# A change to a kernel

A Trainium2 kernel in raw Bass. Each change is traced through the code before it is run; then its result is given, and at the end why.

## The inputs

From the reference program:

~~~python
D_MODEL = 2048
BATCH = 1
SEQ = 256
DEPTH = 1
HEAD_DIM = 64
N_Q_HEADS = 16
N_KV_HEADS = 4
ATTN_WIDTH = N_Q_HEADS * HEAD_DIM
KV_WIDTH = N_KV_HEADS * HEAD_DIM
WINDOW = 128
BLOCK = 128
RWKV_HEAD = 64
N_RWKV_HEADS = 16
RWKV_WIDTH = N_RWKV_HEADS * RWKV_HEAD
DECAY_LORA = 64
AAA_LORA = 64
MV_LORA = 32
GATE_LORA = 160
RWKV_GN_EPS = 64e-5
ATTN_COLS = ATTN_WIDTH + 2 * KV_WIDTH
SHIFT_WIDTH = 3 * RWKV_WIDTH + DECAY_LORA + AAA_LORA + GATE_LORA
IN_WIDTH = ATTN_COLS + SHIFT_WIDTH + 2 * D_MODEL
N_GROUPS = 4
EXPERTS_PER_GROUP = 8
N_EXPERTS = N_GROUPS * EXPERTS_PER_GROUP
TOP_K = 2
EXPERT_HIDDEN = D_MODEL // 4
MOE_BLOCK = 128
NORM_EPS = 1e-5
kernel_name = "hybrid_swa_rwkv7_hmoe"
~~~

The reference program's inputs, by name, type and shape:

~~~text
x: float32 [1, 256, 2048]
attn_norm_w: float32 [1, 2048]
w_in: float32 [1, 2048, 8992]
shift_mix: float32 [1, 3360]
attn_sinks: float32 [1, 16]
rwkv_w0: float32 [1, 1024]
rwkv_w_up: float32 [1, 64, 1024]
rwkv_a0: float32 [1, 1024]
rwkv_a_up: float32 [1, 64, 1024]
rwkv_g_up: float32 [1, 160, 1024]
rwkv_k_k: float32 [1, 1024]
rwkv_k_a: float32 [1, 1024]
rwkv_r_k: float32 [1, 16, 64]
rwkv_ln_w: float32 [1, 1024]
rwkv_ln_b: float32 [1, 1024]
vres_down: float32 [0, 2048, 32]
vres_mix: float32 [0, 32]
vres_up: float32 [0, 32, 1024]
vres_v0: float32 [0, 1024]
w_branch_a: float32 [1, 1024, 2048]
w_branch_b: float32 [1, 1024, 2048]
w_out: float32 [1, 2048, 2048]
ffn_norm_w: float32 [1, 2048]
router_group_w: float32 [1, 2048, 4]
router_group_b: float32 [1, 4]
router_expert_w: float32 [1, 2048, 32]
router_expert_b: float32 [1, 32]
expert_w_gate: float32 [1, 32, 2048, 512]
expert_w_up: float32 [1, 32, 2048, 512]
expert_w_down: float32 [1, 32, 512, 2048]
final_norm_w: float32 [2048]
~~~

## The kernel

This version passes the check below. Parts that the changes do not touch are left out, as marked.

~~~python
import concourse.bass as bass
from concourse import mybir
from contextlib import ExitStack
F32 = mybir.dt.float32
I32 = mybir.dt.int32
ALU = mybir.AluOpType
ACT = mybir.ActivationFunctionType
AX = mybir.AxisListType
P = 128
TOK = 256
TT = TOK // P
D = 2048
KT = D // P
HD = 64
QH, KVH = 16, 4
RW = 1024
RCT = RW // P
HALVES = 2
HJ = RCT // HALVES
LORA = 64
GLORA = 160
NEXP, NGRP, EPG = 32, 4, 8
HID = 512
GE = 4
CAP = 32
GROUPS = NEXP // GE
ATTN_W, KV_W = QH * HD, KVH * HD
Z0 = ATTN_W + 2 * KV_W
LORA0 = Z0 + 3 * RW
LORA_W = 2 * LORA + GLORA
GA0 = LORA0 + LORA_W
GB0 = GA0 + D
NORM_EPS = 1e-5
GN_EPS = 64e-5
DECAY_C = -0.6065306597126334
BIG = 1e30
SLOT = 4096
RING = 4
VEC_ROWS = (("anorm", 16), ("mix", 27), ("k_k", 8), ("k_a", 8), ("r_k", 8), ("a0", 8),
            ("ln_w", 8), ("ln_b", 8))
VEC = {}
# ... lines 42 to 45 left out
NVEC = _at
CONST_COLS = (("ident", 128), ("tri", 256), ("upper", 128), ("ones", 128), ("blk", 128), ("mU", 64), ("mUi", 64),
              ("lvlT", 384), ("m1L", 64), ("eye", 64), ("dist", 256), ("iota", 32))
CC = {}
# ... lines 50 to 53 left out
NCONST = _at
# ... lines 55 to 61 left out
    def put(name, a):
        out[:, CC[name]:CC[name] + a.shape[1]] = a
# ... lines 64 to 71 left out
    lv = [(t < x) & (t // (2 * b) == x // (2 * b)) & (t // b != x // b) for b in (1, 2, 4, 8, 16, 32)]
# ... lines 73 to 79 left out
    def __init__(self, sem):
        self.sem, self.n, self.base = sem, 0, 0
    def on(self, ins):
        ins.then_inc(self.sem, 1)
        self.n += 1
    def last(self, eng):
        eng.wait_ge(self.sem, self.base + self.n)
    def enter(self, i, per):
        self.start, self.per = self.n, per
        self.base, self.n = self.start + i * per, 0
    def leave(self, count):
        assert self.n == self.per, (self.n, self.per)
        self.base, self.n = 0, self.start + count * self.per
def hybrid_layer(nc, a, out):
    with ExitStack() as ctx:
        def sb(name, shape, dt=F32):
            return ctx.enter_context(nc.sbuf_tensor(name, shape, dt))
        sems = {}
        def S(name):
            if name not in sems:
                sems[name] = ctx.enter_context(nc.semaphore(name))
            return sems[name]
        ring = sb("ring", [P, RING, SLOT])
        arena = sb("arena", [P, 17152 + 15360])
# ... lines 104 to 120 left out
        ps = ctx.enter_context(nc.psum_tensor("ps", [P, 8, 512], F32))
        def C(name, n=None, at=0):
            w = dict(CONST_COLS)[name]
            return cst[:, CC[name] + at:CC[name] + at + (n or w)]
        def vec(name, i=0, n=1):
            if name == "fnorm":
                return fnorm[:, i:i + n]
            return vecT[:, VEC[name] + i:VEC[name] + i + n]
        def A(at, n):
            return arena[:, at:at + n]
        def rep(ap, n):
            return ap.unsqueeze(2).to_broadcast([ap.shape[0], ap.shape[1], n])
        def tile16(ap):
            return ap.unsqueeze(1).to_broadcast([P, 16, 64])
        HT, ZB, LZ0, LW0, AT0, T0 = 0, 4096, 10240, 11008, 15104, 17152
# ... lines 136 to 141 left out
        def U(i, n=1):
            return A(T0 + 1024 * i, 1024 * n)
# ... lines 144 to 159 left out
        XS = A(4096, 2048).rearrange("p (k s) -> p k s", k=KT)
        YS = A(6144, 2048)
        SG = A(8192, 512)
        HIDB = A(8704, 512)
        HIDT = A(9216, 512).rearrange("p (k s) -> p k s", k=4)
        OH = A(9728, 256)
        OHW = A(9984, 256)
        CTB = A(10240, 256)
        FW = A(10496, 2048)
        fSG, fHID, fHT = A(4096, 1024), A(5120, 1024), A(6144, 1024)
        gtmp = rs[:, 0:1024].rearrange("p (b n) -> p b n", b=2)
        gate_d = nc.dram_tensor("gate_spill", [P, TT, 2 * D], F32, kind="Internal").ap()
        w_in = a["w_in"][0]
        block = ctx.enter_context(nc.Block())
        def cols(c0, half, w):
            return w_in[:, c0:c0 + w].rearrange("(k p) n -> p k n", p=P)[:, 8 * half:8 * half + 8, :]
        def slot(n, w=512):
            return ring[:, n % RING, 0:8 * w].rearrange("p (k n) -> p k n", k=8)
        NZ = 2
        NQ = NZ + 12
        NG = NQ + 6
        NM = NG + 16
        NO = NM + 8
        NE = NO + 8
        PER_G = 24
        @block.sync
        def _(sp):
            def load(n, dst, src, turn=0, per=0):
                if per or n >= RING:
                    sp.wait_ge(S("chunk_used"), turn * per + (n - RING + 1))
                sp.dma_start(dst, src).then_inc(S(f"slot_full{n % RING}"), 16)
# ... lines 191 to 213 left out
            with sp.Fori(0, GROUPS) as g:
                first = sp.snap(g * GE)
                for c in range(16):
# ... lines 217 to 219 left out
                    dst = ring[:, n % RING, :].rearrange("p (j n) -> p j n", j=GE)
                    src = (eu if c % 2 else eg)[:, bass.ds(first, GE), 2 * HID * k:2 * HID * (k + 1)]
                    sp.dma_start(dst, src).then_inc(S(f"slot_full{n % RING}"), 16)
                for c in range(8):
# ... lines 224 to 231 left out
            with sp.If(over > 0):
                sp.wait_ge(S("chunk_used"), NE + PER_G * GROUPS)
                with sp.Fori(0, NEXP) as e:
                    sp.wait_ge(S("fb_dn_ps"), e * 2 + 1)
                    for s in range(4):
                        w = (eg if s < 2 else eu)[:, bass.ds(e, 1), SLOT * (s % 2):SLOT * (s % 2) + SLOT]
                        sp.dma_start(ring[:, s, :], w.rearrange("p e n -> p (e n)")).then_inc(S("fb_up_in"), 16)
                    sp.wait_ge(S("fb_up_used"), e + 1)
                    for s in range(2):
                        w = ed[:, bass.ds(e, 1), 2 * s:2 * s + 2, :]
                        sp.dma_start(ring[:, s, :].rearrange("p (k n) -> p k n", k=2),
                                     w.rearrange("p e k n -> p (e k) n")).then_inc(S("fb_down_in"), 16)
                sp.nop()
            for t in range(TT):
                sp.wait_ge(S("fin"), t + 1)
                sp.dma_start(out[0].rearrange("(a p) d -> p a d", p=P)[:, t, :], fout[:, t, :]).then_inc(S("stored"), 16)
            sp.wait_ge(S("stored"), 16 * TT)
        @block.gpsimd
        def _(pool):
            pool.memset(vrow[:, :], 0.0).then_inc(S("vrow_zero"), 1)
            pool.wait_ge(S("const_in"), 16)
            for hh in range(HALVES):
                pool.wait_ge(S("lt_done"), hh + 1)
                for lv in range(1, 6):
                    if lv > 1:
                        pool.wait_ge(S("v1_ps"), 5 * hh + lv - 1)
                    pool.tensor_tensor(U(6).rearrange("p (g x) -> p g x", g=16),
                                       U(8).rearrange("p (g x) -> p g x", g=16),
                                       tile16(C("lvlT", 64, 64 * lv)), ALU.mult).then_inc(S("ltm_done"), 1)
        @block.tensor
        def _(pe):
            mm = nc.tensor.matmul
            def full(n, turn=0, per=0):
                pe.wait_ge(S(f"slot_full{n % RING}"), turn * (16 * per // RING) + 16 * (n // RING + 1))
            def tp(o, i):
                return nc.tensor.transpose(o, i, C("ident")[0:i.shape[0], 0:i.shape[0]])
            def transposes(src, ev):
                for g in range(8):
                    t, kq = divmod(g, 4)
                    for q in range(4):
                        k = 4 * kq + q
                        last = tp(ps[:, g, 128 * q:128 * q + 128], src[:, t, 128 * k:128 * k + 128])
                    last.then_inc(S(ev), 1)
            pe.wait_ge(S("const_in"), 16)
            pe.wait_ge(S("vec_in"), 16 * 11)
            tp(ps[:, 0, 0:NVEC], vrow[0:NVEC, :]).then_inc(S("vt_ps"), 1)
            pe.wait_ge(S("vt_done"), 1)
# ... lines 279 to 319 left out
            for h in range(2):
                n = NQ + 4 + h
                full(n)
                for c in range(4):
                    for k in range(8):
                        kk = 8 * h + k
                        st, en = h == 0 and k == 0, h == 1 and k == 7
                        if c < 2:
                            last = mm(ps[:, c, 0:TOK], slot(n)[:, k, 128 * c:128 * c + 128], hT[:, kk, :],
                                      start=st, stop=en)
                        else:
                            last = mm(ps[:, c, 0:KV_W], hT[:, kk, 128 * (c - 2):128 * (c - 2) + 128],
                                      slot(n)[:, k, KV_W:2 * KV_W], start=st, stop=en)
# ... lines 333 to 336 left out
            def gate_half():
                m = gate_part[0]
                gate_part[0] += 1
                b, t, h = m // 4, m // 2 % 2, m % 2
                if h == 0 and m:
                    pe.wait_ge(S("gate_out"), m // 2)
                full(NG + 2 * b + h)
                for k in range(8):
                    last = mm(ps[:, 7, :], hT[:, 8 * h + k, 128 * t:128 * t + 128], slot(NG + 2 * b + h)[:, k, :],
                              start=h == 0 and k == 0, stop=h == 1 and k == 7)
                if t:
                    last.then_inc(S("chunk_used"), 1)
                elif h:
                    last.then_inc(S("gate_ps"), 1)
# ... lines 351 to 354 left out
            for u in range(4):
# ... lines 356 to 358 left out
                for j in range(4):
                    for hp in range(2):
                        r = slice(64 * hp, 64 * hp + 64)
                        last = mm(sc[:, 4 * hp + j, 0:128 * (n + 1)], qT[r, 4 * hg + j, 128 * n:128 * n + 128],
                                  kTa[r, hg, 0:128 * (n + 1)], start=True, stop=True)
                last.then_inc(S("sc_ps"), 1)
                gate_half()
                pe.wait_ge(S("pr_done"), u + 1)
                for kb in range(n + 1):
                    for h in range(8):
                        last = tp(pt[kb][:, h, :], probs[:, h, 128 * kb:128 * kb + 128])
                last.then_inc(S("pt_ps"), 1)
                gate_half()
                pe.wait_ge(S("pt_done"), (1, 2, 4, 6)[u])
                for h in range(8):
                    hp, j = divmod(h, 4)
                    kv = 2 * hg + hp
                    o = ps[64 * (j % 2):64 * (j % 2) + 64, 0, 128 * (2 * hp + j // 2):128 * (2 * hp + j // 2) + 128]
                    for kb in range(n + 1):
                        last = mm(o, vA[:, kb, 64 * kv:64 * kv + 64], probsT[:, kb, h, :], start=kb == 0, stop=kb == n)
                last.then_inc(S("pv_ps"), 1)
            def blk(ap, hp, ci, j, w=64):
                o = w * (8 * hp + 4 * ci + j)
                return ap[:, o:o + w]
            pairs = [(cp, hp, ci, j) for ci in range(2) for j in range(4) for hp in range(2) for cp in range(2)]
            pe.wait_ge(S("lora_done"), 3)
            pe.wait_ge(S("small_in"), 16 * 7)
            for hh in range(HALVES):
                AR = U(0, 2).rearrange("p (j w t) -> p j w t", j=HJ, w=2)
                BT = U(2).rearrange("p (j t) -> p j t", j=HJ)
                KTT = U(3).rearrange("p (j t) -> p j t", j=HJ)
                MVA = U(4, 2)
                UA = U(12, 2)
                if hh:
                    pe.wait_ge(S("y_done"), hh)
                else:
                    pe.wait_ge(S("pv_done"), 4)
                hc = 512 * hh
                for t in range(TT):
                    mm(ps[:, t, :], lz[0:64, 0, 128 * t:128 * t + 128], wua[0:64, hc:hc + 512], start=True, stop=False)
                    last = mm(ps[:, t, :], C("ones")[0:1, :], w0row[0:1, hc:hc + 512], start=False, stop=True)
                last.then_inc(S("wl_ps"), 1)
                for j in range(HJ):
                    last = mm(ps[:, 2 + j // 2, 256 * (j % 2):256 * (j % 2) + 256],
                              wua[64:128, hc + 128 * j:hc + 128 * j + 128], lz[64:128, 0, :], start=True, stop=True)
                last.then_inc(S("a_ps"), 1)
                gate_half()
# ... lines 406 to 413 left out
                for b in range(2):
                    last = mm(ps[:, 1 + b, :], C("blk"), U(7)[:, 512 * b:512 * b + 512], start=True, stop=True)
                last.then_inc(S("ks_ps"), 1)
                gate_half()
# ... lines 418 to 425 left out
                for b in range(2):
                    last = mm(ps[:, 4 + b, :], C("blk"), U(12)[:, 512 * b:512 * b + 512], start=True, stop=True)
                last.then_inc(S("bon_ps"), 1)
                gate_half()
                gate_half()
                def tk(ap, c):
                    return ap[:, 64 * c:64 * c + 64]
                pe.wait_ge(S("arbk"), hh + 1)
                pe.wait_ge(S("vt2_done"), hh + 1)
                pe.wait_ge(S("bon_done"), hh + 1)
                for cp, hp, ci, j in pairs:
                    r, q, c = slice(64 * hp, 64 * hp + 64), slice(64 * cp, 64 * cp + 64), 2 * ci + cp
                    last = mm(ps[q, hp, 256 * ci + 64 * j:256 * ci + 64 * j + 64], tk(AR[r, j, 0, :], c), tk(BT[r, j, :], c),
                              start=True, stop=True)
                last.then_inc(S("l_ps"), 1)
                for cp, hp, ci, j in pairs:
                    r, q, c = slice(64 * hp, 64 * hp + 64), slice(64 * cp, 64 * cp + 64), 2 * ci + cp
                    last = mm(ps[q, 2 + 2 * hp + ci, 128 * j:128 * j + 128], tk(BT[r, j, :], c),
                              AR[r, j, :, 64 * c:64 * c + 64], start=True, stop=True)
# ... lines 445 to 447 left out
                pe.wait_ge(S("lt_done"), hh + 1)
                for cp, hp, ci, j in pairs:
                    r, q, c = slice(64 * hp, 64 * hp + 64), slice(64 * cp, 64 * cp + 64), 2 * ci + cp
                    last = mm(ps[q, 2 * hp + ci, 128 * j:128 * j + 128], tk(KTT[r, j, :], c),
                              AR[r, j, :, 64 * c:64 * c + 64], start=True, stop=True)
                last.then_inc(S("mt_ps"), 1)
                for ci in range(2):
                    for j in range(HJ):
                        last = tp(ps[:, 4 + ci, 128 * j:128 * j + 128], AR[:, j, 0, 128 * ci:128 * ci + 128])
                last.then_inc(S("at_ps"), 1)
                pe.wait_ge(S("mt_done"), hh + 1)
                for ci in range(2):
                    for j in range(HJ):
                        last = tp(ps[:, ci, 128 * j:128 * j + 128], BT[:, j, 128 * ci:128 * ci + 128])
                last.then_inc(S("bt_ps"), 1)
                for cp, hp, ci, j in pairs:
                    q = slice(64 * cp, 64 * cp + 64)
                    last = mm(ps[q, 2 + hp, 256 * ci + 64 * j:256 * ci + 64 * j + 64], blk(U(10), hp, ci, j)[q],
                              blk(U(7), hp, ci, j)[q], start=True, stop=True)
                last.then_inc(S("mv_ps"), 1)
                pe.wait_ge(S("at_done"), hh + 1)
                for ci in range(2):
                    for j in range(HJ):
                        last = tp(ps[:, 4 + ci, 128 * j:128 * j + 128], KTT[:, j, 128 * ci:128 * ci + 128])
                last.then_inc(S("kt_ps"), 1)
                pe.wait_ge(S("bt_done"), hh + 1)
                for lv in range(1, 6):
                    pe.wait_ge(S("xi_done"), 6 * hh + lv)
                    pe.wait_ge(S("ltm_done"), 5 * hh + lv)
                    for cp, hp, ci, j in pairs:
                        q = slice(64 * cp, 64 * cp + 64)
                        last = mm(ps[q, hp, 256 * ci + 64 * j:256 * ci + 64 * j + 64], blk(U(6), hp, ci, j)[q],
                                  blk(U(12), hp, ci, j)[q], start=True, stop=True)
                    last.then_inc(S("v1_ps"), 1)
                    if lv in (2, 4):
                        gate_half()
                    pe.wait_ge(S("v1_done"), 5 * hh + lv)
                    if lv == 1:
                        pe.wait_ge(S("mv_done"), hh + 1)
                        pe.wait_ge(S("kt_done"), hh + 1)
                    for cp, hp, ci, j in pairs:
                        q = slice(64 * cp, 64 * cp + 64)
                        o = slice(256 * ci + 64 * j, 256 * ci + 64 * j + 64)
                        if lv < 5:
                            mm(ps[q, 2 + hp, o], blk(U(13), hp, ci, j)[q], blk(U(14), hp, ci, j)[q],
                               start=True, stop=True)
                        last = mm(ps[q, 4 + hp, o], blk(U(14), hp, ci, j)[q], blk(U(13), hp, ci, j)[q],
                                  start=True, stop=True)
                    last.then_inc(S("w_ps"), 1)
                pe.wait_ge(S("xi_done"), 6 * hh + 6)
                for cp, hp, ci, j in pairs:
                    q = slice(64 * cp, 64 * cp + 64)
                    last = mm(ps[q, 2 + 2 * hp + ci, 128 * j:128 * j + 128], blk(U(13), hp, ci, j)[q],
                              blk(MVA, hp, ci, j, 128)[q], start=True, stop=True)
                last.then_inc(S("ua_ps"), 1)
                pe.wait_ge(S("ua_done"), hh + 1)
                def nU(hp, ci, j):
                    return blk(UA, hp, ci, j, 128)[:, 0:64]
                def nA(hp, ci, j):
                    return blk(UA, hp, ci, j, 128)[:, 64:128]
                for cp, hp, ci, j in pairs:
                    q, r, o = slice(64 * cp, 64 * cp + 64), slice(64 * hp, 64 * hp + 64), slice(256 * ci + 64 * j, 256 * ci + 64 * j + 64)
                    last = mm(ps[r, cp, o], nA(hp, ci, j)[q], blk(U(9), hp, ci, j)[q], start=True, stop=True)
                last.then_inc(S("rb_ps"), 1)
                for cp, hp, ci, j in pairs:
                    q, r, o = slice(64 * cp, 64 * cp + 64), slice(64 * hp, 64 * hp + 64), slice(256 * ci + 64 * j, 256 * ci + 64 * j + 64)
                    last = mm(ps[r, 2 + cp, o], nA(hp, ci, j)[q], blk(U(2), hp, ci, j)[q], start=True, stop=True)
                last.then_inc(S("g_ps"), 1)
                for cp, hp, ci, j in pairs:
                    q, r, o = slice(64 * cp, 64 * cp + 64), slice(64 * hp, 64 * hp + 64), slice(256 * ci + 64 * j, 256 * ci + 64 * j + 64)
                    mm(ps[r, 4 + cp, o], blk(U(3), hp, ci, j)[q], blk(U(7), hp, ci, j)[q], start=True, stop=False)
                    last = mm(ps[r, 4 + cp, o], blk(U(2), hp, ci, j)[q], nU(hp, ci, j)[q], start=False, stop=True)
                last.then_inc(S("f_ps"), 1)
                gate_half()
                pe.wait_ge(S("rb_done"), hh + 1)
                for cp, hp, ci, j in pairs:
                    q, o = slice(64 * cp, 64 * cp + 64), slice(256 * ci + 64 * j, 256 * ci + 64 * j + 64)
                    mm(ps[q, hp, o], blk(U(11), hp, ci, j)[q], blk(U(7), hp, ci, j)[q], start=True, stop=False)
                    last = mm(ps[q, hp, o], blk(U(9), hp, ci, j)[q], nU(hp, ci, j)[q], start=False, stop=True)
                last.then_inc(S("y0_ps"), 1)
                pe.wait_ge(S("g_done"), hh + 1)
                pe.wait_ge(S("f_done"), hh + 1)
                def state(c, hp, j):
                    s = U(14)[:, 0:256] if c == 1 else U(6)[:, 256 * (c - 2):256 * (c - 2) + 256]
                    return s[64 * hp:64 * hp + 64, 64 * j:64 * j + 64]
                for c in (1, 2):
# ... lines 534 to 536 left out
                    for j in range(HJ):
                        for hp in range(2):
                            r = slice(64 * hp, 64 * hp + 64)
                            o = 512 * cp + 256 * ci + 64 * j
                            last = mm(ps[r, 6, 256 * (c - 1) + 64 * j:256 * (c - 1) + 64 * j + 64], U(10)[r, o:o + 64], state(c, hp, j),
# ... lines 542 to 546 left out
                for c in (1, 2, 3):
                    ci, cp = divmod(c, 2)
                    for j in range(HJ):
                        for hp in range(2):
                            r = slice(64 * hp, 64 * hp + 64)
                            last = mm(ps[64 * cp:64 * cp + 64, 2 + hp, 256 * ci + 64 * j:256 * ci + 64 * j + 64],
                                      tk(AR[r, j, 1, :], c), state(c, hp, j), start=True, stop=True)
# ... lines 554 to 601 left out
            AM = rs[:, 0:64].rearrange("p (a e) -> p a e", a=TT)
# ... lines 603 to 610 left out
                def take(b):
                    pe.wait_ge(S(f"b{b}_free"), g * 7 + (uses[b] + 1))
                    uses[b] += 1
# ... lines 614 to 694 left out
        def _(act):
# ... lines 696 to 702 left out
            def rows(name, src, at=0, n=None):
                r = VEC[name] + at
                act.dma_start(vrow[r:r + n, 0:src.shape[-1]], src).then_inc(S("vec_in"), 16)
# ... lines 706 to 723 left out
            act.dma_start(rbias[:, 4:36], a["router_expert_b"][0].partition_broadcast(P)).then_inc(S("rb_in"), 16)
            def squares(src, dst, ev):
                for t in range(TT):
                    f(dst[:, t, :], src[:, t, :], ACT.Square, accum_out=rstd[:, t:t + 1]).then_inc(S(ev), 1)
            for t in range(TT):
                act.wait_ge(S(f"x_in{t}"), 16)
# ... lines 730 to 734 left out
            for t, m in enumerate((128, 128, 32)):
                act.wait_ge(*((S("z_ps"), t + 1) if t < 2 else (S("chunk_used"), NZ)))
                f(lz[0:m, t, :], ps[0:m, 4 + t, 0:TOK], ACT.Copy, scale=omm[0:m, t:t + 1]).then_inc(S("za_done"), 1)
            with act.Fori(0, 3) as i:
                for c in range(8):
                    b, q = divmod(c, 4)
                    if q < 3:
                        act.wait_ge(S("z_ps"), i * 6 + (2 + 3 * b + q + 1))
                    else:
                        act.wait_ge(S("chunk_used"), i * 4 + (NZ + 2 * b + 2))
                    f(zT[:, bass.ds(i * 8 + c, 1), :].rearrange("p a t -> p (a t)"), ps[:, c, 0:TOK], ACT.Copy,
                      scale=omm[:, bass.ds(i * 8 + 3 + c, 1)]).then_inc(S("za_done"), 1)
            act.wait_ge(S("z_done"), 3)
# ... lines 748 to 750 left out
            for c in range(12):
                b, q = divmod(c, 4)
                act.wait_ge(*((S("qkv_ps"), 3 * b + q + 1) if q < 3 else (S("chunk_used"), NQ + 2 * b + 2)))
                if c < 8:
                    f(qT[:, c, :], ps[:, c, 0:TOK], ACT.Copy, scale=HD ** -0.5).then_inc(S("qkv_done"), 1)
                elif c < 10:
                    f(kTa[:, c - 8, :], ps[:, c - 8, 0:TOK], ACT.Copy).then_inc(S("qkv_done"), 1)
                else:
                    f(vA[:, c - 10, :], ps[:, c - 8, 0:KV_W], ACT.Copy).then_inc(S("qkv_done"), 1)
            gate_tile = [0]
            def gate_out():
                q = gate_tile[0]
                gate_tile[0] += 1
                b, t = divmod(q, 2)
                act.wait_ge(*((S("chunk_used"), NG + 2 * b + 2) if t else (S("gate_ps"), b + 1)))
                if q >= 2:
                    act.wait_ge(S(f"gate_stored{t}"), 16 * b)
                f(gtmp[:, t, :], ps[:, 7, :], ACT.Sigmoid).then_inc(S("gate_out"), 1)
                act.wait_ge(S("gate_out"), q + 1)
                act.dma_start(gate_d[:, t, 512 * b:512 * b + 512], gtmp[:, t, :]).then_inc(S(f"gate_stored{t}"), 16)
            for u in range(4):
# ... lines 772 to 777 left out
                for kb in range(n + 1):
                    f(probsT[:, kb, :, :], ps[:, 4 - 2 * kb:6 - 2 * kb, :].rearrange("p b (h q) -> p (b h) q", h=4),
                      ACT.Copy).then_inc(S("pt_done"), 1)
                act.wait_ge(S("pv_ps"), u + 1)
                f(attnT[:, 4 * hg:4 * hg + 4, 128 * n:128 * n + 128], ps[:, 0, :].rearrange("p (c q) -> p c q", c=4),
                  ACT.Copy).then_inc(S("pv_done"), 1)
                gate_out()
            for hh in range(HALVES):
# ... lines 786 to 802 left out
                f(U(11).rearrange("p (b n) -> p b n", b=2), ps[:, 1:3, :], ACT.Sqrt).then_inc(S("nrm_done"), 1)
                gate_out()
                def byhead(dst, banks, ev):
                    f(dst, ps[:, banks:banks + 2, :].rearrange("p b (j h x) -> p (b j) h x", j=4, h=2), ACT.Copy)\
                        .then_inc(S(ev), 1)
                def blocks(ap, w):
                    return ap.rearrange("p (h g x) -> p g h x", h=2, g=8, x=w)
                act.wait_ge(S("vtr_ps"), hh + 1)
                byhead(blocks(U(7), 64), 2, "vt2_done")
                gate_out()
                gate_out()
                act.wait_ge(S("at_ps"), hh + 1)
                byhead(blocks(U(4, 2), 128)[:, :, :, 64:128], 4, "at_done")
                act.wait_ge(S("bt_ps"), hh + 1)
                byhead(blocks(U(2), 64), 0, "bt_done")
                act.wait_ge(S("kt_ps"), hh + 1)
                byhead(blocks(U(3), 64), 4, "kt_done")
                act.wait_ge(S("mv_ps"), hh + 1)
                f(U(4, 2).rearrange("p (g x) -> p g x", g=16)[:, :, 0:64],
                  ps[:, 2:4, :].rearrange("p b (g x) -> p (b g) x", g=8), ACT.Copy).then_inc(S("mv_done"), 1)
                for lv in range(1, 6):
                    act.wait_ge(S("v1_ps"), 5 * hh + lv)
                    f(U(14).rearrange("p (b n) -> p b n", b=2), ps[:, 0:2, :], ACT.Copy).then_inc(S("v1_done"), 1)
                    if lv == 4:
                        gate_out()
                act.wait_ge(S("ua_ps"), hh + 1)
                f(U(12, 2).rearrange("p (b n) -> p b n", b=4), ps[:, 2:6, :], ACT.Copy, scale=-1.0)\
                    .then_inc(S("ua_done"), 1)
                act.wait_ge(S("y0_ps"), hh + 1)
                f(U(8).rearrange("p (b n) -> p b n", b=2), ps[:, 0:2, :], ACT.Copy).then_inc(S("y0_done"), 1)
                gate_out()
                act.wait_ge(S("yc_done"), hh + 1)
                f(U(4), U(5), ACT.Square).then_inc(S("ysq_done"), 1)
                act.wait_ge(S("var_done"), hh + 1)
                f(gn[:, 1, :], gn[:, 1, :], ACT.Sqrt).then_inc(S("gsd_done"), 1)
                gate_out()
            act.wait_ge(S("y_done"), HALVES)
            act.dma_start(x_sb[:, :, :], xv).then_inc(S("x2_in"), 16)
            act.dma_start(rw[:, :, 0:4], a["router_group_w"][0].rearrange("(p k) n -> p k n", p=P)).then_inc(S("rw_in"), 16)
            act.dma_start(rw[:, :, 4:36], a["router_expert_w"][0].rearrange("(p k) n -> p k n", p=P)).then_inc(S("rw_in"), 16)
            assert gate_tile[0] == 16
            act.wait_ge(S("gate_stored0"), 16 * 8)
            act.wait_ge(S("gate_stored1"), 16 * 8)
            for nb in range(4):
# ... lines 847 to 862 left out
            with act.Fori(0, GROUPS) as g:
                act.wait_ge(S("b0_full"), g * 7 + 3)
                f(CTB, ps[:, 6, 0:256], ACT.Copy).then_inc(S("b0_free"), 1)
                act.wait_ge(S("chunk_used"), g * PER_G + (NE + 16))
                f(SG, ps[:, 0, :], ACT.Sigmoid).then_inc(S("sgh_done"), 1)
                act.wait_ge(S("b1_full"), g * 7 + 3)
                f(HIDT.rearrange("p k s -> p (k s)"), ps[:, 7, :], ACT.Copy).then_inc(S("b1_free"), 1)
                act.wait_ge(S("chunk_used"), g * PER_G + (NE + PER_G))
                f(YS.rearrange("p (b n) -> p b n", b=4), ps[:, 2:6, :], ACT.Copy).then_inc(S("ys_done"), 1)
            act.wait_ge(S("b0_free"), 7 * GROUPS + 1)
            act.wait_ge(S("b1_free"), 7 * GROUPS + 1)
            over = act.value_load(flag[0:1, 0:1], min_val=0, max_val=1)
            with act.If(over > 0):
                with act.Fori(0, NEXP) as e:
                    act.wait_ge(S("fb_up_used"), e + 1)
                    f(fSG.rearrange("p (b n) -> p b n", b=2), ps[:, 0:2, :], ACT.Sigmoid).then_inc(S("fb_sg"), 1)
                    act.wait_ge(S("fb_ht_ps"), e + 1)
                    f(fHT.rearrange("p (b n) -> p b n", b=2), ps[:, 4:6, :], ACT.Copy).then_inc(S("fb_ht"), 1)
                act.wait_ge(S("fb_acc"), TT * NEXP + 1)
                act.nop()
# ... lines 883 to 886 left out
        def _(dve):
            v = nc.vector
            st = Steps(S("dve_step"))
            def step(ins):
                st.on(ins)
                st.last(dve)
            def inv_rms(r):
                dve.wait_ge(S("ss_done"), 2 * r + 2)
                v.tensor_scalar(rstd[:, 2:4], rstd[:, 0:2], 1.0 / D, NORM_EPS, ALU.mult, ALU.add).then_inc(S("ms_done"), 1)
                dve.wait_ge(S("rt_done"), r + 1)
                step(v.reciprocal(rstd[:, 4:6], rstd[:, 2:4]))
            def evac(dst, scale, ps_ev, ev):
                for g in range(8):
                    t, kq = divmod(g, 4)
                    dve.wait_ge(S(ps_ev), g + 1)
                    o = dst[:, 4 * kq:4 * kq + 4, 128 * t:128 * t + 128]
                    i = ps[:, g, :].rearrange("p (k t) -> p k t", k=4)
                    if scale:
                        v.tensor_tensor(o, i, rep(vec(scale, 4 * kq, 4), 128), ALU.mult).then_inc(S(ev), 1)
                    else:
                        v.tensor_copy(o, i).then_inc(S(ev), 1)
            inv_rms(0)
            for t in range(TT):
# ... lines 910 to 929 left out
            for u in range(4):
# ... lines 931 to 941 left out
                step(v.tensor_tensor(amax[:, :], amax[:, :], sink[:, 8 * hg:8 * hg + 8], ALU.max))
                step(v.tensor_tensor(aes[:, :], sink[:, 8 * hg:8 * hg + 8], amax[:, :], ALU.subtract))
                v.tensor_tensor(probs[:, :, 0:w], probs[:, :, 0:w], rep(amax[:, :], w), ALU.subtract)\
                    .then_inc(S("sm_done"), 1)
                dve.wait_ge(S("ex_done"), 2 * u + 2)
# ... lines 947 to 952 left out
            for hh in range(HALVES):
                def ch(ap):
                    return ap.rearrange("p (j t) -> p j t", j=HJ)
                def g16(ap):
                    return ap.rearrange("p (g x) -> p g x", g=16)
                c0 = HJ * hh
                zr, zk, zv = (zT[:, 8 * w + c0:8 * w + c0 + HJ, :] for w in range(3))
                AR = U(0, 2).rearrange("p (j w t) -> p j w t", j=HJ, w=2)
# ... lines 961 to 971 left out
                v.tensor_tensor(ch(U(12)), ch(U(12)), rep(vec("r_k", c0, HJ), TOK), ALU.mult).then_inc(S("rk_done"), 1)
                dve.wait_ge(S("nrm_done"), hh + 1)
                step(v.tensor_scalar(U(11), U(11), 1e-12, None, ALU.max))
                step(v.reciprocal(U(11), U(11)))
                step(v.tensor_tensor(U(6), U(6), U(11), ALU.mult))
                dve.wait_ge(S("P_done"), hh + 1)
                v.tensor_tensor(AR[:, :, 0, :], ch(U(6)), ch(U(10)), ALU.mult)
                v.tensor_tensor(AR[:, :, 1, :], zr, ch(U(8)), ALU.mult)
                step(v.tensor_tensor(U(11), U(6), U(5), ALU.mult))
                v.tensor_tensor(U(2), U(11), U(9), ALU.mult)
                v.tensor_copy(pend[:, :].rearrange("p (b a j) -> p b a j", b=2, a=2),
                              U(8).rearrange("p (j a b t) -> p b a j t", j=HJ, a=2, b=2)[:, :, :, :, 63])
                v.tensor_tensor(ch(U(3)), zk, ch(U(9)), ALU.mult).then_inc(S("arbk"), 1)
                dve.wait_ge(S("arbk"), hh + 1)
                dve.wait_ge(S("bon_ps"), hh + 1)
                v.tensor_tensor(zr, ps[:, 4:6, :].rearrange("p b (j t) -> p (b j) t", j=2), zv, ALU.mult)\
                    .then_inc(S("bon_done"), 1)
                dve.wait_ge(S("l_ps"), hh + 1)
                v.tensor_tensor(g16(U(12)), ps[:, 0:2, :].rearrange("p b (g x) -> p (b g) x", g=8), tile16(C("m1L")),
                                ALU.mult).then_inc(S("x0_done"), 1)
                dve.wait_ge(S("x0_done"), hh + 1)
                step(v.scalar_tensor_tensor(out=g16(U(12)), in0=g16(U(12)), scalar=-1.0, in1=tile16(C("eye")),
                                            op0=ALU.mult, op1=ALU.add))
                dve.wait_ge(S("lt_ps"), hh + 1)
                lt = ps[:, 2:6, :].rearrange("p b (g w x) -> p (b g) w x", g=4, w=2)
                v.tensor_tensor(g16(U(8)), lt[:, :, 0, :], tile16(C("mU")), ALU.mult)
                v.tensor_tensor(g16(U(9)), lt[:, :, 1, :], tile16(C("mUi")), ALU.mult).then_inc(S("lt_done"), 1)
                dve.wait_ge(S("lt_done"), hh + 1)
                step(v.tensor_tensor(g16(U(14)), g16(U(8)), tile16(C("lvlT", 64)), ALU.mult))
                v.scalar_tensor_tensor(out=g16(U(13)), in0=g16(U(14)), scalar=-1.0, in1=tile16(C("eye")),
                                       op0=ALU.mult, op1=ALU.add).then_inc(S("xi_done"), 1)
                dve.wait_ge(S("mt_ps"), hh + 1)
                mt = ps[:, 0:4, :].rearrange("p b (g w x) -> p (b g) w x", g=4, w=2)
                v.tensor_tensor(g16(U(10)), mt[:, :, 0, :], tile16(C("mU")), ALU.mult)
                v.tensor_tensor(g16(U(11)), mt[:, :, 1, :], tile16(C("mUi")), ALU.mult).then_inc(S("mt_done"), 1)
                for lv in range(1, 6):
                    dve.wait_ge(S("w_ps"), 5 * hh + lv)
                    dve.wait_ge(S("xi_done"), 6 * hh + lv)
                    p2 = "p (b n) -> p b n"
                    if lv < 5:
                        v.tensor_tensor(U(12).rearrange(p2, b=2), U(12).rearrange(p2, b=2), ps[:, 2:4, :], ALU.subtract)
                    v.tensor_tensor(U(13).rearrange(p2, b=2), U(13).rearrange(p2, b=2), ps[:, 4:6, :], ALU.subtract)\
                        .then_inc(S("xi_done"), 1)
                dve.wait_ge(S("rb_ps"), hh + 1)
                for cp in range(2):
                    for ci in range(2):
                        rt = AR[:, :, 1, 128 * ci + 64 * cp:128 * ci + 64 * cp + 64]
                        last = v.tensor_tensor(rt, rt, ps[:, cp, 256 * ci:256 * ci + 256].rearrange(
                            "p (j x) -> p j x", j=HJ), ALU.add)
                last.then_inc(S("rb_done"), 1)
                dve.wait_ge(S("g_ps"), hh + 1)
                v.tensor_tensor(g16(U(10)), ps[:, 2:4, :].rearrange("p b (g x) -> p (b g) x", g=8), tile16(C("eye")),
                                ALU.add).then_inc(S("g_done"), 1)
                dve.wait_ge(S("f_ps"), hh + 1)
                v.tensor_tensor(g16(U(14)), ps[:, 4:6, :].rearrange("p b (g x) -> p (b g) x", g=8),
                                rep(pend[:, :], 64), ALU.mult).then_inc(S("f_done"), 1)
                dve.wait_ge(S("f_done"), hh + 1)
                for c in (1, 2):
                    ci, cp = divmod(c, 2)
                    o = 8 * cp + 4 * ci
                    s = U(6)[:, 256 * (c - 1):256 * c]
                    dve.wait_ge(S("s_ps"), 2 * hh + c)
                    step(v.tensor_tensor(s.rearrange("p (j x) -> p j x", j=HJ),
                                         ps[:, 6, 256 * (c - 1):256 * c].rearrange("p (j x) -> p j x", j=HJ),
# ... lines 1036 to 1039 left out
                Y = U(8)
                y2 = Y.rearrange("p (h n) -> p h n", h=2)
                step(v.tensor_tensor(y2[64:128], y2[64:128], ps[64:128, 2:4, :], ALU.add))
                step(v.tensor_tensor(y2[0:64, :, 256:512], y2[0:64, :, 256:512], ps[0:64, 2:4, 256:512], ALU.add))
                step(v.tensor_reduce(gn[:, 0, :], g16(Y), AX.X, ALU.add))
                step(v.tensor_scalar(gn[:, 0, :], gn[:, 0, :], 1.0 / HD, None, ALU.mult))
                v.tensor_tensor(g16(U(5)), g16(Y), rep(gn[:, 0, :], 64), ALU.subtract).then_inc(S("yc_done"), 1)
                dve.wait_ge(S("ysq_done"), hh + 1)
                step(v.tensor_reduce(gn[:, 1, :], g16(U(4)), AX.X, ALU.add))
                v.tensor_scalar(gn[:, 1, :], gn[:, 1, :], 1.0 / HD, GN_EPS, ALU.mult, ALU.add).then_inc(S("var_done"), 1)
                dve.wait_ge(S("gsd_done"), hh + 1)
# ... lines 1051 to 1092 left out
            def R(at, n, w=None):
                r = rs[:, at:at + TT * n]
                return r.rearrange("p (a n) -> p a n", a=TT)
            AM, WT, POS, WOV = R(0, 32), R(64, 32), R(128, 32), R(192, 32)
            LG, EL, EQ, OH1 = R(256, 36), R(416, 32), R(480, 32), R(544, 32)
            GX, EX = R(400, 4), rs[:, 408:410]
            GM, GI, GOH, GS = rs[:, 608:610], rs[:, 610:612], R(612, 4), rs[:, 620:622]
            M1, M2, MI, W1, W2 = (rs[:, 622 + 2 * i:624 + 2 * i] for i in range(5))
            CNT = rs[:, 640:641]
            TMP = R(648, 32)
# ... lines 1103 to 1105 left out
            def both(ap, n):
                return ap.unsqueeze(1).to_broadcast([P, TT, n])
            step(v.tensor_tensor(LG, ps[:, 0:2, 0:36], both(rbias[:, :], 36), ALU.add))
            gl = LG[:, :, 0:4]
            step(v.tensor_reduce(GM, gl, AX.X, ALU.max))
            v.tensor_tensor(GX, gl, rep(GM, 4), ALU.subtract).then_inc(S("rt_in"), 1)
            step(v.tensor_tensor(GOH, gl, rep(GM, 4), ALU.is_equal))
            step(v.scalar_tensor_tensor(out=GOH, in0=GOH, scalar=-64.0, in1=both(iota[:, 0:4], 4), op0=ALU.mult, op1=ALU.add))
            step(v.tensor_reduce(GI, GOH, AX.X, ALU.min))
            step(v.tensor_tensor(GOH, GOH, rep(GI, 4), ALU.is_equal))
            step(v.tensor_scalar(GOH, GOH, 1.0, BIG, ALU.subtract, ALU.mult))
            step(v.tensor_copy(EL, LG[:, :, 4:36]))
            el8 = rs[:, 416:480].rearrange("p (g e) -> p g e", g=8)
            step(v.tensor_tensor(el8, el8, rep(rs[:, 612:620], 8), ALU.add))
            def first_best(m, oh):
                step(v.tensor_reduce(m, EL, AX.X, ALU.max))
                step(v.tensor_tensor(oh, EL, rep(m, 32), ALU.is_equal))
                step(v.scalar_tensor_tensor(out=oh, in0=oh, scalar=-64.0, in1=both(iota, 32), op0=ALU.mult, op1=ALU.add))
                step(v.tensor_reduce(MI, oh, AX.X, ALU.min))
                step(v.tensor_tensor(oh, oh, rep(MI, 32), ALU.is_equal))
            first_best(M1, OH1)
            step(v.scalar_tensor_tensor(out=EL, in0=OH1, scalar=-3 * BIG, in1=EL, op0=ALU.mult, op1=ALU.add))
            first_best(M2, EQ)
            v.tensor_tensor(EX, M2, M1, ALU.subtract).then_inc(S("rt_in"), 1)
            v.tensor_tensor(AM, OH1, EQ, ALU.add).then_inc(S("picks"), 1)
            dve.wait_ge(S("rt_ex"), 2)
# ... lines 1132 to 1147 left out
            v.tensor_scalar(flag[0:1, 0:1], CNT[0:1], CAP + 0.5, None, ALU.is_ge).then_inc(S("flag_set"), 1)
            for ev in ("b0_free", "b1_free", "hid_done"):
                dve.sem_inc(S(ev), 1)
            with dve.Fori(0, GROUPS) as g:
                st.enter(g, 2)
                full = [0, 0]
                def got(b):
                    full[b] += 1
                    dve.wait_ge(S(f"b{b}_full"), g * 7 + full[b])
# ... lines 1157 to 1185 left out
            with dve.If(over > 0):
                dve.sem_inc(S("fb_acc"), 1)
                with dve.Fori(0, NEXP) as e:
                    dve.wait_ge(S("fb_sg"), e + 1)
                    p2 = "p (b n) -> p b n"
                    v.tensor_tensor(fHID.rearrange(p2, b=2), fSG.rearrange(p2, b=2), ps[:, 0:2, :], ALU.mult)\
                        .then_inc(S("fb_silu"), 1)
# ... lines 1193 to 1208 left out
_INS = ["x", "attn_norm_w", "w_in", "shift_mix", "attn_sinks", "rwkv_w0", "rwkv_w_up", "rwkv_a0", "rwkv_a_up",
# ... lines 1210 to 1212 left out
def kernel(**inputs):
# ... lines 1214 to 1222 left out
    for key, arr in arrays.items():
        aps[key[3:]] = nc.dram_tensor(key, arr.shape, _mybir.dt.from_np(arr.dtype), kind="ExternalInput").ap()
    out = nc.dram_tensor("out", (1, TOK, D), F32, kind="ExternalOutput").ap()
# ... lines 1226 to 1229 left out
~~~

## The check

Each version is built for the chip and then run in the instruction-level simulator with its race detector on. The run must end, and the outputs must be finite and agree with the reference within bounds. A version can fail by a data race, a semaphore race, a deadlock, NaN or inf, wrong values, a read of memory that it has not written, or a refusal by the build. The simulator fills memory that was never written with NaN and refuses most reads of bytes that still belong to an earlier tile.

## Change 1, to the kernel above

~~~diff
--- before.py
+++ after.py
@@ -254,7 +254,7 @@
                 pool.wait_ge(S("lt_done"), hh + 1)
                 for lv in range(1, 6):
                     if lv > 1:
-                        pool.wait_ge(S("v1_ps"), 5 * hh + lv - 1)
+                        pool.wait_ge(S("v1_ps"), 10 * hh + 2 * (lv - 1))
                     pool.tensor_tensor(U(6).rearrange("p (g x) -> p g x", g=16),
                                        U(8).rearrange("p (g x) -> p g x", g=16),
                                        tile16(C("lvlT", 64, 64 * lv)), ALU.mult).then_inc(S("ltm_done"), 1)
@@ -381,6 +381,7 @@
                 o = w * (8 * hp + 4 * ci + j)
                 return ap[:, o:o + w]
             pairs = [(cp, hp, ci, j) for ci in range(2) for j in range(4) for hp in range(2) for cp in range(2)]
+            quads = [(cp, ci, j) for ci in range(2) for j in range(4) for cp in range(2)]
             pe.wait_ge(S("lora_done"), 3)
             pe.wait_ge(S("small_in"), 16 * 7)
             for hh in range(HALVES):
@@ -472,29 +473,35 @@
                 last.then_inc(S("kt_ps"), 1)
                 pe.wait_ge(S("bt_done"), hh + 1)
                 for lv in range(1, 6):
-                    pe.wait_ge(S("xi_done"), 6 * hh + lv)
                     pe.wait_ge(S("ltm_done"), 5 * hh + lv)
-                    for cp, hp, ci, j in pairs:
-                        q = slice(64 * cp, 64 * cp + 64)
-                        last = mm(ps[q, hp, 256 * ci + 64 * j:256 * ci + 64 * j + 64], blk(U(6), hp, ci, j)[q],
-                                  blk(U(12), hp, ci, j)[q], start=True, stop=True)
-                    last.then_inc(S("v1_ps"), 1)
+                    for hp in range(2):
+                        pe.wait_ge(S("x_done"), 10 * hh + 2 * (lv - 1) + hp + 1)
+                        for cp, ci, j in quads:
+                            q = slice(64 * cp, 64 * cp + 64)
+                            last = mm(ps[q, hp, 256 * ci + 64 * j:256 * ci + 64 * j + 64], blk(U(6), hp, ci, j)[q],
+                                      blk(U(12), hp, ci, j)[q], start=True, stop=True)
+                        last.then_inc(S("v1_ps"), 1)
                     if lv in (2, 4):
                         gate_half()
-                    pe.wait_ge(S("v1_done"), 5 * hh + lv)
                     if lv == 1:
                         pe.wait_ge(S("mv_done"), hh + 1)
                         pe.wait_ge(S("kt_done"), hh + 1)
-                    for cp, hp, ci, j in pairs:
-                        q = slice(64 * cp, 64 * cp + 64)
-                        o = slice(256 * ci + 64 * j, 256 * ci + 64 * j + 64)
-                        if lv < 5:
-                            mm(ps[q, 2 + hp, o], blk(U(13), hp, ci, j)[q], blk(U(14), hp, ci, j)[q],
-                               start=True, stop=True)
-                        last = mm(ps[q, 4 + hp, o], blk(U(14), hp, ci, j)[q], blk(U(13), hp, ci, j)[q],
-                                  start=True, stop=True)
-                    last.then_inc(S("w_ps"), 1)
-                pe.wait_ge(S("xi_done"), 6 * hh + 6)
+                    for w, ev in ((0, "w_ps"), (1, "wt_ps"))[lv == 5:]:
+                        for hp in range(2):
+                            if not w or lv == 5:
+                                pe.wait_ge(S("v1_done"), 10 * hh + 2 * (lv - 1) + hp + 1)
+                            if w:
+                                pe.wait_ge(S("xt_done"), 12 * hh + 2 * (lv - 1) + hp + 1)
+                            for cp, ci, j in quads:
+                                q = slice(64 * cp, 64 * cp + 64)
+                                o = slice(256 * ci + 64 * j, 256 * ci + 64 * j + 64)
+                                v1, xt = blk(U(14), hp, ci, j)[q], blk(U(13), hp, ci, j)[q]
+                                if w:
+                                    last = mm(ps[q, 4 + hp, o], v1, xt, start=True, stop=True)
+                                else:
+                                    last = mm(ps[q, 2 + hp, o], xt, v1, start=True, stop=True)
+                            last.then_inc(S(ev), 1)
+                pe.wait_ge(S("xt_done"), 12 * hh + 12)
                 for cp, hp, ci, j in pairs:
                     q = slice(64 * cp, 64 * cp + 64)
                     last = mm(ps[q, 2 + 2 * hp + ci, 128 * j:128 * j + 128], blk(U(13), hp, ci, j)[q],
@@ -821,8 +828,11 @@
                 f(U(4, 2).rearrange("p (g x) -> p g x", g=16)[:, :, 0:64],
                   ps[:, 2:4, :].rearrange("p b (g x) -> p (b g) x", g=8), ACT.Copy).then_inc(S("mv_done"), 1)
                 for lv in range(1, 6):
-                    act.wait_ge(S("v1_ps"), 5 * hh + lv)
-                    f(U(14).rearrange("p (b n) -> p b n", b=2), ps[:, 0:2, :], ACT.Copy).then_inc(S("v1_done"), 1)
+                    for hp in range(2):
+                        act.wait_ge(S("v1_ps"), 10 * hh + 2 * (lv - 1) + hp + 1)
+                        if lv > 1:
+                            act.wait_ge(S("wt_ps"), 10 * hh + 2 * (lv - 2) + hp + 1)
+                        f(U(14)[:, 512 * hp:512 * hp + 512], ps[:, hp, :], ACT.Copy).then_inc(S("v1_done"), 1)
                     if lv == 4:
                         gate_out()
                 act.wait_ge(S("ua_ps"), hh + 1)
@@ -990,8 +1000,8 @@
                 v.tensor_tensor(g16(U(12)), ps[:, 0:2, :].rearrange("p b (g x) -> p (b g) x", g=8), tile16(C("m1L")),
                                 ALU.mult).then_inc(S("x0_done"), 1)
                 dve.wait_ge(S("x0_done"), hh + 1)
-                step(v.scalar_tensor_tensor(out=g16(U(12)), in0=g16(U(12)), scalar=-1.0, in1=tile16(C("eye")),
-                                            op0=ALU.mult, op1=ALU.add))
+                v.scalar_tensor_tensor(out=g16(U(12)), in0=g16(U(12)), scalar=-1.0, in1=tile16(C("eye")),
+                                       op0=ALU.mult, op1=ALU.add).then_inc(S("x_done"), 2)
                 dve.wait_ge(S("lt_ps"), hh + 1)
                 lt = ps[:, 2:6, :].rearrange("p b (g w x) -> p (b g) w x", g=4, w=2)
                 v.tensor_tensor(g16(U(8)), lt[:, :, 0, :], tile16(C("mU")), ALU.mult)
@@ -999,19 +1009,22 @@
                 dve.wait_ge(S("lt_done"), hh + 1)
                 step(v.tensor_tensor(g16(U(14)), g16(U(8)), tile16(C("lvlT", 64)), ALU.mult))
                 v.scalar_tensor_tensor(out=g16(U(13)), in0=g16(U(14)), scalar=-1.0, in1=tile16(C("eye")),
-                                       op0=ALU.mult, op1=ALU.add).then_inc(S("xi_done"), 1)
+                                       op0=ALU.mult, op1=ALU.add).then_inc(S("xt_done"), 2)
                 dve.wait_ge(S("mt_ps"), hh + 1)
                 mt = ps[:, 0:4, :].rearrange("p b (g w x) -> p (b g) w x", g=4, w=2)
                 v.tensor_tensor(g16(U(10)), mt[:, :, 0, :], tile16(C("mU")), ALU.mult)
                 v.tensor_tensor(g16(U(11)), mt[:, :, 1, :], tile16(C("mUi")), ALU.mult).then_inc(S("mt_done"), 1)
                 for lv in range(1, 6):
-                    dve.wait_ge(S("w_ps"), 5 * hh + lv)
-                    dve.wait_ge(S("xi_done"), 6 * hh + lv)
-                    p2 = "p (b n) -> p b n"
-                    if lv < 5:
-                        v.tensor_tensor(U(12).rearrange(p2, b=2), U(12).rearrange(p2, b=2), ps[:, 2:4, :], ALU.subtract)
-                    v.tensor_tensor(U(13).rearrange(p2, b=2), U(13).rearrange(p2, b=2), ps[:, 4:6, :], ALU.subtract)\
-                        .then_inc(S("xi_done"), 1)
+                    for w, ev in ((0, "w_ps"), (1, "wt_ps"))[lv == 5:]:
+                        for hp in range(2):
+                            dve.wait_ge(S(ev), (8, 10)[w] * hh + 2 * (lv - 1) + hp + 1)
+                            x = U(12 + w)[:, 512 * hp:512 * hp + 512]
+                            if w:
+                                dve.wait_ge(S("xt_done"), 12 * hh + 2 * (lv - 1) + hp + 1)
+                            else:
+                                dve.wait_ge(S("x_done"), 10 * hh + 2 * (lv - 1) + hp + 1)
+                            v.tensor_tensor(x, x, ps[:, 2 + 2 * w + hp, :], ALU.subtract)\
+                                .then_inc(S(("x_done", "xt_done")[w]), 1)
                 dve.wait_ge(S("rb_ps"), hh + 1)
                 for cp in range(2):
                     for ci in range(2):
~~~

### Trace

1. The diff, hunk by hunk.
- Pool: the wait before each mask multiply into U(6) at lv > 1 becomes `v1_ps >= 10*hh + 2*(lv-1)`.
- PE: adds `quads`, which is `pairs` without hp (16 items per half).
- PE level loop: v1 is split by hp into banks 0 and 1, waiting on `x_done`. The w products (banks 2, 3) signal `w_ps` and the wt products (banks 4, 5) signal `wt_ps`. The final wait is `xt_done >= 12*hh+12`.
- ACT: the U(14) copy is split into two 512-column halves, with an added `wt_ps` wait.
- DVE: U(12) init now increments `x_done` by 2 in place of a `step`. U(13) init increments `xt_done` by 2. The level loop becomes half-size subtractions.

2. Do the counts agree?
- `v1_ps` gets 2 per level, 10 per hh. Pool at hh=0, lv=2 waits for 2, and at hh=1, lv=5 for 18, which is both halves of lv=4. `v1_done` also gets 10.
- `x_done` gets 2 + 4*2 = 10. PE at lv=1 waits for 1 and 2, at lv=3 for 5 and 6, at lv=5 for 9 and 10.
- `xt_done` gets 2 + 5*2 = 12, and the last wait is 12.
- `w_ps` gets 8 (lv 1 to 4) and `wt_ps` gets 10, matching `(8, 10)[w] * hh`.
- The slice `[lv == 5:]` gives both entries for lv < 5 and only wt at lv=5.
Every count is reachable and none overshoots. Each of these semaphores is incremented by one engine only, in that engine's order.

3. Slices and operands. `blk` with w=64 starts at 64*(8*hp+4*ci+j), so hp=0 owns columns 0..511 and hp=1 owns 512..1023. The ACT slice `U(14)[:, 512 * hp:512 * hp + 512]` and the DVE slice `U(12 + w)[:, 512 * hp:...]` match. Bank `2 + 2 * w + hp` is 2, 3 for w and 4, 5 for wt, the banks PE writes. Each DVE subtraction takes one PSUM input and one SBUF input, all F32, which is legal.
The increments of 2 sit beside the Trainium skill's overview line that compute semaphores step by 1. Nothing printed shows a refusal of a larger step, so this remains a small doubt about the build.

4. Does PE start v1 of lv=1 too early, with `xi_done` gone? U(12) is covered by `x_done`. ACT's later write of U(14) must follow the DVE init of U(13), which reads U(14). PE has already waited on `mt_done >= hh+1`, signalled by a DVE instruction after that init. The Trainium skill's PSUM page calls the VectorE queue strict FIFO, while its VectorE page warns that adjacent dependent operations still need a semaphore. The reader here is two operations ahead of the signaller, and the same-queue pattern (`lt_done` covering U(8)) is how this kernel already signals pairs. It adds no new hole.

5. PSUM reuse.
- Banks 0 and 1: v1 at lv=2 overwrites what ACT read at lv=1. PE waited for `v1_done` 1 and 2 in the w phase of lv=1. At lv=1, `bt_done` protects them.
- Banks 2 and 3: w at lv=2 follows PE's wait for `x_done` 3 and 4, the DVE reads of lv=1. At lv=1, `mv_done` protects them.
- Banks 4 and 5: wt at lv=2 waits for `xt_done` 3 and 4. At lv=1, `kt_done`.
No bank is touched by two engines at once.

6. SBUF overwrites.
- U(6): Pool writes after both `v1_ps` of the previous level, so PE's reads are over.
- U(14) half hp: ACT at lv=2 waits for `wt_ps` 1 + hp. The w reads precede the wt reads on PE, where matmuls complete in order.
- U(12) half hp: written after `w_ps`, which follows v1's reads.
- U(13) half hp: written after `wt_ps`, and all w and wt reads of that half precede it.
Write-after-read holds throughout.

7. Read-after-write on U(13). Which line gives PE the updated half before the w product reads it? The product is `last = mm(ps[q, 2 + hp, o], xt, v1, ...)` with `xt = blk(U(13), hp, ci, j)[q]`. The waits are:
`if not w or lv == 5: pe.wait_ge(S("v1_done"), ...)`
`if w: pe.wait_ge(S("xt_done"), ...)`
With w=0 only `v1_done` is waited for. The removed code began each level with `xi_done >= 6*hh+lv`, which came from the U(13) init at lv=1 and from the U(13) subtraction after that, and covered this read.

8. Run lv=1 and lv=2 at hh=0. At lv=1 the U(13) init is covered as in step 4 through `mt_done`. DVE then runs, in order: x hp0 (`x_done`=3), x hp1 (4), xt hp0 after `wt_ps`>=1 (`xt_done`=3), xt hp1 after `wt_ps`>=2 (4). PE at lv=2 waits for `ltm_done` 2, `x_done` 3 and 4, runs v1, runs `gate_half`, waits for `v1_done` 3, and reads U(13) columns 0..511. The needed event is `xt_done` = 3.

9. Could another wait imply it?
- `x_done` 4 is the DVE instruction before xt hp0, so it says nothing about a later write.
- `ltm_done` 2 comes from Pool after `v1_ps` 2, with no DVE xt event.
- `v1_done` 3 comes from ACT after `v1_ps` 3 and `wt_ps` 1. Both are PE events. `wt_ps` 1 is what permits the DVE write to start, not its end.
- `gate_half` waits for `gate_out` and slot loads, from ACT and DMA.
- PE's own latest `xt_done` wait, in wt of lv=1, was for 1 and 2, the init.
No chain reaches xt hp0 or hp1 of lv=1. The DVE write of U(13) and PE's read of the same bytes are unordered.

10. The same gap recurs. At lv=3 hp=0 PE needs `xt_done` 5 but its last wait was for 4; at lv=4 it needs 7 and has seen 6. For hp=1 the needs are 4, 6 and 8, also unmet before w. At lv=5 there is no w product, and wt waits for 9 and 10. The last product `ua_ps` waits for 12. In hh=1 the gap repeats with 12 added.

11. Deadlock? PE v1 needs x of the previous level, DVE x needs `w_ps` of the previous level, and ACT's added `wt_ps` wait is for products PE issues before the v1 that ACT already awaits. At lv=4 `gate_half` still comes before the waits for ACT's copies, and ACT's `gate_out` follows both copies. There is no cycle.

12. Weighing. Counts, banks, overwrites and progress hold. The one hole is the missing `xt_done` wait before the w products at lv 2 to 4. In time, v1 plus the ACT copy may often let the DVE write finish first, so values could come out right, but nothing orders the two accesses and the race detector should report them. A refusal over increments of 2 is the lesser possibility. The forecast is a data race on U(13), first at hh=0, lv=2.

Verdict before the run: it fails with a data race (chance of passing: 6 in 100).

### Result

The version failed with a data race.

~~~text
RaceCondition: Single-core race (core 0)
READ(arena) without proper synchronization with prior op WRITE(arena) which is DVE instruction #135, but this READ is only synchronized with DVE instructions through #134.
Prior Instruction I-5081 : DVE TensorTensor wait:S[xt_done]>=1 out=[dt.float32@arena_set+30464:[[32512, 128], [1, 512]]] in=[dt.float32@arena_set+30464:[[32512, 128], [1, 512]], dt.float32@ps_set+2048:[[4096, 128], [1, 512]]] op=AluOpType.subtract  update:S[xt_done]++1
Current Instruction I-1609 :  PE Matmult wait:S[v1_done]>=3 out=[dt.float32@ps_set+1024:[[4096, 64], [1, 64]]] in=[dt.float32@arena_set+31488:[[32512, 64], [1, 64]], dt.float32@arena_set+30464:[[32512, 64], [1, 64]]] start_tensor_calc=True stop_tensor_calc=True tile_size=(64, 64) tile_position=(0, 0) 
  F
~~~

## Trying a fix

Step 7 names the fault and step 8 its first case: DVE #135 writes arena+30464, U(13) hp 0, from bank 4 at lv 1, while the PE product into bank 2 waits only for `v1_done` >= 3. Step 10 lists the other levels and halves that the repair must cover.

~~~diff
--- before.py
+++ after.py
@@ -491,6 +491,5 @@
                             if not w or lv == 5:
                                 pe.wait_ge(S("v1_done"), 10 * hh + 2 * (lv - 1) + hp + 1)
-                            if w:
-                                pe.wait_ge(S("xt_done"), 12 * hh + 2 * (lv - 1) + hp + 1)
+                            pe.wait_ge(S("xt_done"), 12 * hh + 2 * (lv - 1) + hp + 1)
                             for cp, ci, j in quads:
                                 q = slice(64 * cp, 64 * cp + 64)
~~~

Each w product now waits for the subtraction of its own half: counts 3 and 4 at lv 2, 5 and 6 at lv 3, 7 and 8 at lv 4, plus 12 in the second hh. DVE needs only the previous level's `wt_ps`, already issued by PE, so no cycle appears. The repeated waits before wt are met already. The split halves, banks and totals stay. A pass is likely; a later fault hidden by this early stop remains possible. Chance of passing: 92 in 100.

The patched version passed the check.

The run confirms the race is gone and no second one follows, in the simulator; the patched version was not run on a chip. The patch cures the fault and adds no surplus order; w gives up only its unsafe early start. Two forecast phrases need correcting: at lv 1 the wait covers the init (counts 1 and 2), not a subtraction, and "DVE needs only the previous level's `wt_ps`" omits `w_ps`, also signalled earlier.

## Why change 1 failed

The rule comes from the Trainium skill's architecture overview: engines run in parallel, and unsynchronised access to the same memory is a real hazard. PE's read must therefore wait for the end of DVE's write. Before the change, `xi_done` at `6 * hh + lv`, at the top of each level, protected this read. A chip could read stale or partly updated U(13); not run.

The trace in hindsight. The forecast of the trace was right. Step 7 decided it by finding that w=0 lacks the `xt_done` wait; steps 8 and 9 gave the level, half and needed value. The patched version, which keeps the increments by 2 on `x_done` and `xt_done`, settles step 3's doubt about the build. It also settles step 11 in the simulator: the split waits do not hang. The repeats in step 10 follow from the code, but the failing run stopped at the first pair, and no run showed them separately. Step 12's remark that values "could come out right" was not run either.

To carry over. When one progress semaphore is split into two and products are reordered, list every operand of each product and find the wait that covers its latest write. A wait that implies the write was permitted to start does not cover its end.
